# A change to a kernel

A Trainium2 kernel in Tile for eight cores. Each change is traced through the code before it is run; then its result is given, and at the end why.

## The inputs

From the reference program:

~~~python
D_MODEL = 1024
BATCH = 1
SEQ = 512
DEPTH = 1
PLE_DIM = 256
HEAD_DIM = 64
MOBA_HEADS = 8
MOBA_BLOCK = 256
MOBA_TOPK = 3
MOBA_Q_CHUNK = 32
NSA_HEADS = 8
NSA_KV_GROUPS = 2
NSA_HPG = NSA_HEADS // NSA_KV_GROUPS
NSA_CMP_LEN = 32
NSA_CMP_STRIDE = 16
NSA_CMP_HIDDEN = 2 * HEAD_DIM
NSA_SEL_BLOCK = 64
NSA_SEL_TOPN = 16
NSA_WINDOW = 512
NSA_Q_CHUNK = 64
WIN_Q_BLOCK = 128
REL_BUCKETS = 32
REL_MAX_DIST = 128
N_ATTN_HEADS = MOBA_HEADS + NSA_HEADS
MOBA_WIDTH = MOBA_HEADS * HEAD_DIM
NSA_WIDTH = NSA_HEADS * HEAD_DIM
NSA_KV_WIDTH = NSA_KV_GROUPS * HEAD_DIM
NSA_GATE_COLS = 3 * NSA_HEADS
MERGE_COLS = 2 * D_MODEL
IN_SIZES = (MOBA_WIDTH, MOBA_WIDTH, MOBA_WIDTH, NSA_WIDTH) + (NSA_KV_WIDTH,) * 6 + (NSA_GATE_COLS, MERGE_COLS)
IN_COLS = 3 * MOBA_WIDTH + NSA_WIDTH + 6 * NSA_KV_WIDTH + NSA_GATE_COLS + MERGE_COLS
D_FF = 128 * (-(-8 * D_MODEL // (3 * 128)))
CONV_W = 3
RMS_EPS = 1e-6
SCALE = HEAD_DIM ** -0.5
kernel_name = 'hybrid_moba_nsa_convffn_ple'
~~~

The reference program's inputs, by name, type and shape, before any split over the cores:

~~~text
x: bfloat16 [1, 512, 1024]
p: bfloat16 [1, 1, 512, 256]
rel_bias: bfloat16 [16, 32]
attn_norm: bfloat16 [1, 1024]
w_in: bfloat16 [1, 1024, 4888]
moba_q_gain: bfloat16 [1, 64]
moba_k_gain: bfloat16 [1, 64]
nsa_q_gain: bfloat16 [1, 64]
nsa_k_gain: bfloat16 [1, 3, 64]
cmp_pos_k: bfloat16 [1, 32, 64]
cmp_w1_k: bfloat16 [1, 2048, 128]
cmp_w2_k: bfloat16 [1, 128, 64]
cmp_pos_v: bfloat16 [1, 32, 64]
cmp_w1_v: bfloat16 [1, 2048, 128]
cmp_w2_v: bfloat16 [1, 128, 64]
w_br_moba: bfloat16 [1, 512, 1024]
w_br_nsa: bfloat16 [1, 512, 1024]
w_o: bfloat16 [1, 1024, 1024]
ffn_norm: bfloat16 [1, 1024]
w_up: bfloat16 [1, 1024, 5632]
conv_w: bfloat16 [1, 3, 5632]
conv_b: bfloat16 [1, 5632]
w_down: bfloat16 [1, 2816, 1024]
w_ple_gate: bfloat16 [1, 1024, 1024]
w_ple: bfloat16 [1, 256, 1024]
~~~

## The kernel

This version passes the check below. Parts that the changes do not touch are left out, as marked.

~~~python
import math
import ml_dtypes
import numpy as np
import concourse.bass as bass
from concourse import mybir
RG = [list(range(8))]
BF = mybir.dt.bfloat16
F16 = mybir.dt.float16
F32 = mybir.dt.float32
AF = mybir.ActivationFunctionType
ALU = mybir.AluOpType
AX = mybir.AxisListType
EPS = 1e-6
BIG = 1e30
def input_shard_spec():
    cores = ("core_a", "core_b", "hbm")
    return {"x": (None, cores, None), "p": (None, None, cores, None)}
def _bucket(d):
    n = np.maximum(d, 0)
    nf = np.maximum(n, 1).astype(np.float32)
    large = 16 + (
        np.log(nf / np.float32(16)).astype(np.float32)
        / np.float32(math.log(128 / 16))
        * np.float32(16)
    ).astype(np.int32)
    return np.where(n < 16, n, np.minimum(large, 31))
def _onehot():
    d = np.arange(113)
    b = _bucket(d)
    oh = np.zeros((32, 113), np.float32)
    oh[b, d] -= 1.0
    oh[31, :] += 1.0
    return np.concatenate([oh[:, ::-1], oh], 1)
ORDER = """
C0:P C1:P expA:A nA:D D0:P sqC:A K2a:D S9:P D1:P t9:D K2as:G e9:A T9:P V0:P
K2b:A p9:A K2bs:G glT:A S1:P ve0:A msC:P t1:D gps:P PV9:P hid:P lnC:A V1:P hsl:D
ge:A e1:A gate:D S10:P exC:A S4:P t10:D mg0:P ve1:A wT:D e10:A S7:P T10:P T1:P
t4:D p10:A mg1:P t7:D e4:A S2:P p1:D S8:P e7:A h1:D T4:P t2:D PV10:P V3:P
h2:G h3:G p4:D e2:A h4:D S6:P t8:D h5:G T7:P mg2:P ve3:A t6:D h6:A e8:A
p7:D h7:G T2:P e6:A PV7:P h8:D mg3:P p2:D S5:P h9:G mgc0:A T8:P kv:P t5:D
T6:P S3:P p6:A kraw:D mg4:P e5:A kcr:G t3:D mg5:P vce:A csq:D e3:A PV6:P T5:P
cms:P p8:D mg6:P cln:A T3:P cex:A PV8:P kcT:D S0:P p3:D sc:P n11:D t0:D ya1:A
n21:G V2:P c1:D e0:A c2:D c3:D mg7:P pc:A ve2:A S11:P pcp:P mgc1:A t11:D T0:P
pcT:D PV4:P e11:A PV3:P PV2:P p0:A ocm:P PV1:P p5:A d1:D PV0:P d2:D T11:P w0:P
d3:D n13:D p11:A PV5:P oc:D n23:G ya3:A PV11:P w1:P n12:D n10:D w2:P o13:D n22:G
ya2:A n20:G o11:D ya0:A w3:P o12:D w4:P y1:D y2:D w5:P y3:D w6:P o10:D yt3:P
yt1:P yt2:P y0:D w7:P yc1:A yt0:P yc0:D
"""
def kernel(tc, ins, outs):
    nc = tc.nc
    mm = nc.tensor.matmul
    tr = nc.tensor.transpose
    act = nc.scalar.activation
    ET = mybir.EngineType
    ident_np = np.eye(128, dtype=np.float32)
    blk = np.zeros((128, 128), np.float32)
    blk[:64, :64] = 1.0
    blk[64:, 64:] = 1.0
    c16 = nc.inline_tensor(np.concatenate([ident_np, blk, ident_np[::-1]], 1).astype(np.float16), name="c16")
    oh_d = nc.inline_tensor(_onehot().astype(ml_dtypes.bfloat16), name="oh_d")
    i24 = nc.inline_tensor(np.eye(24, dtype=np.float32).astype(np.float16), name="i24")
    NB = 1376
    with (
        tc.sbuf_pool(name="const", bufs=1) as C,
        tc.sbuf_pool(name="work", bufs=2) as W,
        tc.sbuf_pool(name="att", bufs=4) as A,
        tc.psum_pool(name="ps", bufs=1) as PS,
        tc.tile_pool(name="dram", bufs=1, space=bass.MemoryType.DRAM) as D,
        nc.allow_low_precision(reason="fp16/bf16 operands with fp32 accumulation"),
        nc.allow_non_contiguous_dma(reason="small strided parameter loads"),
    ):
        def bank(tag, shape, dt=F32):
            return PS.tile(shape, dt, tag=tag, name="bank_" + tag, bufs=2)
        sched = tc.manual_schedule(engines={ET.PE, ET.Activation, ET.DVE, ET.SP, ET.Pool})
        sched.__enter__()
        load = nc.sync.dma_start
        k16 = C.tile([128, 384], F16, name="k16")
        nc.scalar.dma_start(out=k16[:, 0:128], in_=c16[:, 0:128])
        id16 = k16[:, 0:128]
        blk16 = k16[:, 128:256]
        flip = k16[:, 256:384]
        xo = C.tile([64, 1024], BF, name="xo")
        load(out=xo[:], in_=ins["x"][0])
        rows = C.tile([8, 128], BF, name="rows")
        nc.scalar.dma_start(out=rows[:], in_=ins["attn_norm"][0].rearrange("(k p) -> k p", p=128))
        rbT = C.tile([32, 2, 8], BF, name="rbT")
        nc.scalar.dma_start(out=rbT[:], in_=ins["rel_bias"].rearrange("(a h) b -> b a h", a=2))
        oh = C.tile([32, 226], BF, name="oh")
        nc.scalar.dma_start(out=oh[:], in_=oh_d[:, :])
        nc.scalar.preload_act_table_set("natural_log_exp_and_others")
        rows2 = C.tile([20, 128], BF, name="rows2")
        nc.vector.memset(rows2[:], 0.0)
        vpid = nc.vector.partition_id()
        epst = C.tile([128, 1], F32, name="epst")
        nc.vector.memset(epst[:], EPS)
        ones = C.tile([128, 512], F16, name="ones")
        nc.vector.memset(ones[:], 1.0)
        ones16 = ones[:, 0:128]
        bsb = C.tile([2, NB], BF, name="bsb")
        nc.vector.memset(bsb[:, 0:143], 0.0)
        nc.vector.memset(bsb[:, 256:895], BIG)
        nc.vector.memset(bsb[:, 1008:NB], 0.0)
        pid = nc.sync.partition_id()
        gid = pid // 4
        qid = pid % 4
        ppid = nc.gpsimd.partition_id()
        apid = nc.scalar.partition_id()
        vq8 = (vpid % 4) * 8
        aq8 = (apid % 4) * 8
        vg4 = (vpid // 4) * 4
        win = ins["w_in"][0]
        winp = win.rearrange("(k p) n -> p k n", p=128)
        wm = C.tile([128, 8, 664], BF, name="wm", tag="s4")
        w1 = C.tile([128, 2, 4, 128], BF, name="w1")
        strip = C.tile([128, 2, 512], BF, name="strip")
        vext = C.tile([128, 3, 4, 65], F16, name="vext")
        vce = C.tile([31, 65], F16, name="vce")
        ub = [C.tile([128, 514], BF, name="ub%d" % i) for i in range(2)]
        sel = C.tile([24, 3], F16, name="sel")
        w2 = C.tile([128, 2, 64], BF, name="w2")
        def load_wm(items):
            for dst, off, own in items:
                load(
                    out=wm[:, :, dst : dst + 64],
                    in_=winp[:, :, off : off + 512][:, :, bass.ds((pid if own else gid) * 64, 64)],
                )
        load_wm([(0, 0, 1), (64, 1536, 1), (128, 512, 1), (192, 2304, 0)])
        nc.gpsimd.memset(strip[:, :, 0:256], 0.0)
        nc.gpsimd.memset(vext[:, :, :, 64:65], 1.0)
        nc.gpsimd.memset(vce[:, 64:65], 1.0)
        for u_ in ub:
            nc.gpsimd.memset(u_[:, 0:2], 0.0)
        sml = nc.gpsimd.dma_start
        sml(out=rows2[0:1, 0:64], in_=ins["moba_q_gain"][:, :])
        sml(out=rows2[0:1, 64:128], in_=ins["nsa_q_gain"][:, :])
        sml(out=rows2[2:3, 0:64], in_=ins["moba_k_gain"][:, :])
        sml(out=rows2[1:4, 64:128], in_=ins["nsa_k_gain"][0])
        sml(out=rows2[4:12, :], in_=ins["ffn_norm"][0].rearrange("(k p) -> k p", p=128))
        for s_, nm in enumerate(("cmp_pos_k", "cmp_pos_v")):
            sml(
                out=rows2[12 + 4 * s_ : 16 + 4 * s_, :],
                in_=ins[nm][0].rearrange("(i a) d -> i (a d)", a=2)[bass.ds((ppid % 4) * 4, 4), :],
            )
        bdr = D.tile([2, NB], BF, name="bdr")
        rv = C.tile([128, 2, 256], BF, name="rv", tag="m1")
        cbT = C.tile([31, 512], BF, name="cbT")
        wmg = C.tile([128, 8, 256], BF, name="wmg")
        wbr = C.tile([128, 2, 4, 1024], BF, name="wbr", tag="wbr")
        wo = C.tile([128, 8, 1024], BF, name="wo")
        wup = C.tile([128, 8, 2, 352], BF, name="wup")
        wdn = C.tile([128, 2, 1024], BF, name="wdn")
        wpl = C.tile([128, 2, 1024], BF, name="wpl")
        wpg = C.tile([128, 8, 1024], BF, name="wpg")
        def load_br():
            nc.vector.memset(wbr[0:1, 0, 0, 0:1], 0.0)
            for k in range(0, 4, 2):
                for a, nm in enumerate(("w_br_moba", "w_br_nsa")):
                    load(out=wbr[:, a, k : k + 2], in_=ins[nm][0].rearrange("(k p) n -> p k n", p=128)[:, k : k + 2])
            for k in range(0, 8, 2):
                load(out=wo[:, k : k + 2], in_=ins["w_o"][0].rearrange("(k p) n -> p k n", p=128)[:, k : k + 2])
        def load_up(part):
            up_src = ins["w_up"][0].rearrange("(k p) (a c) -> p k a c", p=128, a=2)
            for a, k in ((0, 0), (0, 4), (1, 0), (1, 4)):
                if (a + k == 5) == part:
                    load(out=wup[:, k : k + 4, a, :], in_=up_src[:, k : k + 4, a, bass.ds(pid * 352, 352)])
        def load_ffn():
            nc.vector.memset(wup[0:1, 4, 1, 0:1], 0.0)
            load_up(True)
            load(out=wpl[:], in_=ins["w_ple"][0].rearrange("(k p) n -> p k n", p=128))
            for i in range(2):
                load(out=wdn[:, i, :], in_=ins["w_down"][0, bass.ds(pid * 352 + i * 128, 128), :])
        def load_last():
            wdl = C.tile([96, 8, 1024], BF, name="wdl", tag="wbr")
            nc.vector.memset(wdl[0:1, 0, 0:1], 0.0)
            for r in range(0, 8, 4):
                load(out=wdl[:, r : r + 4], in_=ins["w_down"][0].rearrange("(r c) n -> c r n", c=352)[256:352, r : r + 4])
            st["wdl"] = wdl
        def load_ple():
            nc.vector.memset(wpg[0:1, 0, 0:1], 0.0)
            for k in range(0, 8, 2):
                load(out=wpg[:, k : k + 2], in_=ins["w_ple_gate"][0].rearrange("(k p) n -> p k n", p=128)[:, k : k + 2])
        po = C.tile([64, 256], BF, name="po")
        cwr = C.tile([4, 2, 352], BF, name="cwr")
        hT = C.tile([128, 2, 8, 256], F16, name="hT", tag="s2")
        gcol = C.tile([128, 28], F32, name="gcol")
        pos16 = C.tile([128, 8], F16, name="pos16")
        gq = C.tile([128, 1], F32, name="gq")
        def hk(k, r0=0, r1=8):
            return hT[:, k // 4, r0:r1, (k % 4) * 64 : (k % 4) * 64 + 64]
        tab = C.tile([32, 2], BF, name="tab")
        nc.vector.tensor_copy(tab[:].unsqueeze(2), rbT[:, :, bass.ds(vpid, 1)])
        def bias_row():
            bp = bank("c", [2, 226])
            mm(bp[:], lhsT=tab[:], rhs=oh[:], start=True, stop=True)
            nc.vector.tensor_copy(bsb[:, 143:256], bp[:, 0:113])
            nc.vector.tensor_copy(bsb[:, 895:1008], bp[:, 113:226])
# ... lines 197 to 210 left out
        def load_rest():
# ... lines 212 to 221 left out
            for s_, nm in enumerate(("cmp_w1_k", "cmp_w1_v")):
                load(out=w1[:, s_], in_=ins[nm][0].rearrange("(i p) h -> p i h", p=128)[:, bass.ds(qid * 4, 4), :])
            load(out=wmg[:], in_=winp[:, :, 2840:4888][:, :, bass.ds(pid * 256, 256)])
        def warm(n, tag):
            wps = bank(tag, [128, 512])
            for _ in range(n):
                mm(wps[:], lhsT=ones16, rhs=ones[:], start=True, stop=True)
        def proj(ps, c0, m, k0=0, k1=8):
            for k in range(k0, k1):
                mm(ps[0:m], lhsT=wm[:, k, c0 : c0 + m], rhs=hk(k), start=(k == 0), stop=(k == 7))
        def norm1(ps, lo):
            sq = W.tile([128, 512], F16, name="sq", tag="h1")
            act(sq[lo:], ps[lo:], AF.Square, scale=0.125)
            return sq
        def norm2(sq, lo, tag):
            ms = bank(tag, [128, 512])
            mm(ms[lo:], lhsT=blk16[lo:, lo:], rhs=sq[lo:], start=True, stop=True)
            return ms
        def norm2b(ms, lo):
            rsv = W.tile([128, 512], F32, name="rsv", tag="f0")
            act(rsv[lo:], ms[lo:], AF.Ln, bias=epst[lo:])
            act(rsv[lo:], rsv[lo:], AF.Exp, scale=-0.5)
            return rsv
        def norm3(ps, lo, gain, rsv, name):
            out = C.tile([128, 512], F16, name=name)
            nc.vector.scalar_tensor_tensor(
                out=out[lo:], in0=ps[lo:], scalar=gain[lo:], in1=rsv[lo:], op0=ALU.mult, op1=ALU.mult
            )
            return out
        warm(3, "b")
        rps = bank("c", [128, 8])
        mm(rps[:], lhsT=rows[:], rhs=id16[0:8, 0:8], start=True, stop=True)
        nc.vector.tensor_copy(gcol[:, 20:28], rps[:])
        xop = [bank("a", [128, 2, 2, 64]) for _ in range(2)]
        for j in range(4):
            for h in range(2):
                mm(xop[j // 2][:, j % 2, h], lhsT=xo[:, (h * 4 + j) * 128 : (h * 4 + j + 1) * 128], rhs=id16[0:64, 0:64], start=True, stop=True)
        xq = C.tile([128, 2, 2, 2, 64], BF, name="xq", tag="m2")
        xT = C.tile([128, 8, 64], F32, name="xT")
        xTv = xT[:].rearrange("p (h i j) f -> p i j h f", h=2, i=2)
        xg = C.tile([128, 8, 64], F32, name="xg", tag="m4")
        xgv = xg[:].rearrange("p (h i j) f -> p i j h f", h=2, i=2)
        gv = gcol[:, 20:28].rearrange("p (h i j) -> p i j h", h=2, i=2)
        def xgain(i):
            for j in range(2):
                nc.vector.tensor_tensor(
                    out=xgv[:, i, j], in0=xop[i][:, j], in1=gv[:, i, j].unsqueeze(2).to_broadcast([128, 2, 64]), op=ALU.mult
                )
# ... lines 270 to 279 left out
        r0 = C.tile([128, 64], F32, name="r0")
        act(r0[:], s0[:], AF.Ln, bias=epst[:])
        act(r0[:], r0[:], AF.Exp, scale=-0.5)
        hown = C.tile([128, 8, 64], F16, name="hown")
        with tc.collective(replica_groups=RG, shared_outs=[hT[:]], sems=2) as cc:
            for hh in range(2):
                hs_ = slice(hh * 4, hh * 4 + 4)
                nc.vector.tensor_tensor(out=hown[:, hs_], in0=xg[:, hs_], in1=r0[:].unsqueeze(1).to_broadcast([128, 4, 64]), op=ALU.mult)
                r = cc.sems[hh]
                inc = cc.remote_dma_broadcast_einops(
                    hT[:, hh], hown[:, hs_].rearrange("p k f -> p (k f)"), remote_sem=r, repeat="R p f -> S p R f"
                )
                cc.wait_inc(r, inc, acquire=[hT[:, hh]])
        hV = C.tile([128, 2, 4, 512], F16, name="hV", tag="s1")
        for t in range(4):
            for hh in range(2):
                nc.gpsimd.tensor_copy(
                    hV[:, hh, t].rearrange("p (k r f) -> p k r f", k=4, r=2),
                    hT[:, hh, 2 * t : 2 * t + 2].rearrange("p r (k f) -> p k r f", k=4),
# ... lines 299 to 314 left out
        rps2 = bank("c", [128, 20])
        mm(rps2[:], lhsT=rows2[:], rhs=id16[0:20, 0:20], start=True, stop=True)
        nc.vector.tensor_copy(gcol[:, 0:20], rps2[:])
        nc.vector.tensor_copy(pos16[:], rps2[:, 12:20])
        nc.vector.tensor_scalar(out=gq[:], in0=gcol[:, 0:1], scalar1=-0.125, scalar2=None, op0=ALU.mult)
        msA = norm2(sqA, 0, "c")
        rvp = [bank("ac"[h], [128, 256]) for h in range(2)]
        for h in range(2):
            mm(rvp[h][:], lhsT=flip, rhs=rv[:, h], start=True, stop=True)
        rsB = W.tile([128, 512], F32, name="rsv", tag="f0")
        rsA = W.tile([128, 512], F32, name="rsv", tag="f0")
        qT = C.tile([128, 512], F16, name="qT")
        kT = C.tile([128, 512], F16, name="kT")
        hi, lo = slice(384, 512), slice(0, 384)
        def normA(c):
            nc.vector.scalar_tensor_tensor(out=qT[:, c], in0=psA[:, c], scalar=gq[:], in1=rsA[:, c], op0=ALU.mult, op1=ALU.mult)
# ... lines 331 to 340 left out
        K2 = C.tile([128, 2, 488], F16, name="K2", tag="m3")
        psD = bank("d", [128, 512])
        glT = C.tile([24, 512], F16, name="glT")
        hsl = C.tile([128, 62], F32, name="hsl")
        wT = C.tile([128, 512], F16, name="wT")
        hrec = C.tile([128, 8, 62], F32, name="hrec", tag="m2")
        gate = C.tile([128, 3, 4], F32, name="gate")
        yt = C.tile([128, 4, 128], F16, name="yt")
        ynsa = C.tile([128, 4, 64], F32, name="ynsa")
        pcT = C.tile([31, 4, 128], F16, name="pcT")
        mgs = C.tile([128, 8, 2, 64], F16, name="mgs", tag="m4")
        mgr = C.tile([128, 8, 2, 64], F16, name="mgr")
        mg_ps = {}
        ATT = [(0, kT, 0), (64, kT, 1), (64, wT, 1)]
        units = [(qt, ai) for qt in (3, 2, 1, 0) for ai in range(3)]
        def mg_send():
            with tc.collective(replica_groups=RG, shared_outs=[mgr[:]], sems=1) as cc:
                (r,) = cc.sems
                inc = cc.remote_dma_broadcast_einops(
                    mgr[:].rearrange("p r a f -> p r (a f)"), mgs[:].rearrange("p r a f -> p r (a f)"),
                    remote_sem=r, rearrange="R p S f -> S p R f",
                )
                cc.wait_inc(r, inc, acquire=[mgr[:]])
        st = {}
        po_all = [bank("c", [128, 2, 3, 65]) for _ in range(2)]
        po_t = {qt: po_all[qt % 2][:, qt // 2] for qt in range(4)}
        tasks = {}
        def task(name, eng, fn, deps=(), take=(), give=(), tail=0.0, lag=0.0, at=0.0):
            tasks[name] = dict(eng=eng, fn=fn, deps=list(deps), take=take, give=give, tail=tail, lag=lag, at=at)
        def copy_on(e, out, in_):
            if e == "A":
                act(out, in_, AF.Copy)
            else:
                nc.vector.tensor_copy(out, in_)
        def f_projC(k0):
            return lambda e: proj(psC, 256, 128, k0, k0 + 4)
        def f_projD(k0):
            return lambda e: proj(psD, 384, 88, k0, k0 + 4)
# ... lines 379 to 382 left out
        def f_sqC(e):
            st["sqC"] = norm1(psC, 64)
        def f_msC(e):
            st["msC"] = norm2(st["sqC"], 64, "a")
        def f_lnC(e):
            st["rsC"] = W.tile([128, 512], F32, name="rsv", tag="f0")
            act(st["rsC"][64:], st["msC"][64:], AF.Ln, bias=epst[64:])
# ... lines 390 to 397 left out
        task("nA", {"D": 0.53}, lambda e: normA(lo), ["expA"], give=[("b", "psA")])
        task("psA", {"P": 0.001}, lambda e: None, take=["b"])
        task("psC", {"P": 0.001}, lambda e: None, take=["d"])
        task("psD", {"P": 0.001}, lambda e: None, take=["d"])
        for i, (n_, ps) in enumerate((("K2a", psC), ("K2b", psD))):
            task(n_, {"D": 0.58, "A": 0.48}, lambda e, i=i, ps=ps: copy_on(e, K2[0:64, i, :], ps[0:64, bass.ds(vq8 if e == "D" else aq8, 488)]),
                 ["sqC" if i == 0 else "D1"])
            task(n_ + "s", {"G": 0.53}, lambda e, i=i: nc.gpsimd.tensor_copy(K2[64:128, i, 0:487], K2[0:64, i, 1:488]), [n_])
        task("glT", {"A": 0.48, "D": 0.6}, lambda e: copy_on(e, glT[:], psD[64:88, :]), ["D1", "K2b"], give=[("d", "psD")])
        def f_val(t):
            def f(e):
                st["v", t] = bank("b", [128, 192])
                for k in range(8):
                    mm(st["v", t][:], lhsT=hV[:, k // 4, t, (k % 4) * 128 : (k % 4) * 128 + 128], rhs=wm[:, k, 472:664], start=(k == 0), stop=(k == 7))
            return f
# ... lines 413 to 416 left out
        def f_hid(e):
            hps = bank("b", [128, 2, 31])
            st["hps"] = hps
            for s_ in range(2):
                for i in range(4):
                    mm(hps[:, s_], lhsT=w1[:, s_, i, :], rhs=pos16[:, s_ * 4 + i : s_ * 4 + i + 1].to_broadcast([128, 31]), start=(i == 0), stop=False)
                for i in range(4):
                    mm(hps[:, s_], lhsT=w1[:, s_, i, :], rhs=K2[:, s_, 2 * i : 2 * i + 481 : 16], start=False, stop=(i == 3))
        def f_hsl(e):
            copy_on(e, hsl[:], st["hps"][:].rearrange("p a b -> p (a b)"))
            with tc.collective(replica_groups=RG, shared_outs=[hrec[:]], sems=1) as cc:
                (r,) = cc.sems
                inc = cc.remote_dma_broadcast_einops(hrec[:], hsl[:], remote_sem=r, repeat="R p f -> S p R f")
                cc.wait_inc(r, inc, acquire=[hrec[:]])
            load_br()
        task("hid", {"P": 0.35}, f_hid, ["K2as", "K2bs"], take=["b"], at=4.9)
        task("hsl", {"D": 0.14, "A": 0.13}, f_hsl, ["hid"], give=[("b", "hid")], lag=3.0)
        def f_S(u):
            def f(e):
                qt, ai = units[u]
                n = (qt + 1) * 128
                b, kt_, h = ATT[ai]
                st["s", u] = bank("a", [128, 512])
                mm(st["s", u][:, :n], lhsT=qT[b : b + 64, qt * 128 : (qt + 1) * 128], rhs=kt_[b : b + 64, 0:n], start=True, stop=True)
            return f
        def f_ttr(u):
            def f(e):
                qt, ai = units[u]
                n = (qt + 1) * 128
                cs = A.tile([128, 512], F32, name="cs")
                cm = A.tile([128, 1], F32, name="cm")
                nc.vector.tensor_tensor_reduce(
                    out=cs[:, :n], in0=st["s", u][:, :n], in1=strip[:, ATT[ai][2], 384 - qt * 128 : 512], scale=1.0, scalar=3e38,
                    op0=ALU.add, op1=ALU.min, accum_out=cm[:],
                )
                st["cs", u] = cs, cm
            return f
        def f_exp(u):
            def f(e):
                n = (units[u][0] + 1) * 128
                cs, cm = st["cs", u]
                st["pe", u] = A.tile([128, 512], F16, name="pe")
                act(st["pe", u][:, :n], cs[:, :n], AF.Exp, scale=-1.0, bias=cm[:])
            return f
        def f_T(u):
            def f(e):
                st["pt", u] = bank("b", [128, 4, 128], F16)
                for j in range(units[u][0] + 1):
                    tr(st["pt", u][:, j], st["pe", u][:, j * 128 : (j + 1) * 128], id16)
            return f
        def f_pts(u):
            def f(e):
                n = units[u][0] + 1
                st["pts", u] = A.tile([128, 4, 128], F16, name="pts")
                copy_on(e, st["pts", u][:, :n], st["pt", u][:, :n])
            return f
        def f_PV(u):
            def f(e):
                qt, ai = units[u]
                for j in range(qt + 1):
                    mm(po_t[qt][:, ai], lhsT=st["pts", u][:, j], rhs=vext[:, ai, j, :], start=(j == 0), stop=(j == qt))
            return f
        for u, (qt, ai) in enumerate(units):
            U = str(u)
            task("S" + U, {"P": 0.11 + 0.067 * (qt + 1)}, f_S(u), (["nA"] if qt < 3 else []) + (["wT"] if ai == 2 else []), take=["a"], at=1.9)
            task("t" + U, {"D": 0.07 + 0.134 * (qt + 1)}, f_ttr(u), ["S" + U], take=["cs"], give=[("a", "S" + U)])
            task("e" + U, {"A": 0.18 + 0.107 * (qt + 1)}, f_exp(u), ["t" + U], take=["pe"], give=[("cs", "t" + U)])
# ... lines 484 to 486 left out
        def f_gps(e):
            st["gps"] = bank("d", [128, 3, 4])
            for t in range(4):
                mm(st["gps"][:, :, t], lhsT=glT[:, t * 128 : (t + 1) * 128], rhs=sel[:], start=True, stop=True)
        ge = C.tile([128, 3, 4], F32, name="ge")
        def f_gate(e):
            nc.vector.tensor_scalar(out=ge[:], in0=ge[:], scalar1=1.0, scalar2=None, op0=ALU.add)
            nc.vector.reciprocal(gate[:], ge[:])
        task("gps", {"P": 0.13}, f_gps, ["glT"], take=["d"])
        task("ge", {"A": 0.07}, lambda e: act(ge[:], st["gps"][:], AF.Exp, scale=-1.0), ["gps"], give=[("d", "gps")])
        task("gate", {"D": 0.35}, f_gate, ["ge"])
        hx = C.tile([128, 2, 31], F32, name="hx")
        hz = C.tile([128, 2, 31], F32, name="hz")
        hid = C.tile([128, 2, 31], F16, name="hid")
        V = nc.vector
        on = {"D": nc.vector, "G": nc.gpsimd}
        task("h1", {"D": 0.33}, lambda e: V.tensor_reduce(
            out=hx[:].rearrange("p a b -> p (a b)"), in_=hrec[:, bass.ds(vg4, 4), :].rearrange("p r f -> p f r"), axis=AX.X, op=ALU.add), ["hsl"])
        task("h2", {"D": 0.14, "G": 0.22}, lambda e: on[e].tensor_tensor(out=hz[:], in0=hx[:], in1=hx[:], op=ALU.mult), ["h1"])
        task("h3", {"D": 0.1, "G": 0.18}, lambda e: on[e].tensor_scalar(out=hz[:], in0=hz[:], scalar1=0.044715, scalar2=1.0, op0=ALU.mult, op1=ALU.add), ["h2"])
        task("h4", {"D": 0.14}, lambda e: V.scalar_tensor_tensor(
            out=hz[:], in0=hz[:], scalar=-2.0 * math.sqrt(2.0 / math.pi), in1=hx[:], op0=ALU.mult, op1=ALU.mult), ["h3"])
        task("h5", {"D": 0.1, "G": 0.18}, lambda e: on[e].tensor_scalar(out=hz[:], in0=hz[:], scalar1=80.0, scalar2=None, op0=ALU.min), ["h4"])
        task("h6", {"A": 0.15}, lambda e: act(hz[:], hz[:], AF.Exp), ["h5"])
        task("h7", {"D": 0.1, "G": 0.18}, lambda e: on[e].tensor_scalar(out=hz[:], in0=hz[:], scalar1=1.0, scalar2=None, op0=ALU.add), ["h6"])
        task("h8", {"D": 0.46}, lambda e: V.reciprocal(hz[:], hz[:]), ["h7"])
        task("h9", {"D": 0.14, "G": 0.22}, lambda e: on[e].tensor_tensor(out=hid[:], in0=hx[:], in1=hz[:], op=ALU.mult), ["h8"])
        kraw = C.tile([128, 31], F32, name="kraw")
        csq = C.tile([128, 31], F16, name="csq")
        kcr = C.tile([128, 31], F32, name="kcr")
        crs = C.tile([128, 31], F32, name="crs")
        kcT = C.tile([128, 31], F16, name="kcT")
        def f_kv(e):
            st["kv"] = bank("d", [128, 96])
            mm(st["kv"][64:128, 0:31], lhsT=w2[:, 0], rhs=hid[:, 0], start=True, stop=True)
            mm(st["kv"][0:31, 32:96], lhsT=hid[:, 1], rhs=w2[:, 1], start=True, stop=True)
        def f_cms(e):
            st["cms"] = bank("d", [128, 32])
            mm(st["cms"][64:128, 0:31], lhsT=blk16[64:, 64:], rhs=csq[64:128], start=True, stop=True)
        def f_sc(e):
            sc = bank("d", [128, 4, 32])
            st["sc"] = sc
            for t in range(4):
                mm(sc[:, t, 0:31], lhsT=qT[64:128, t * 128 : (t + 1) * 128], rhs=kcT[64:128, :], start=True, stop=False)
                mm(sc[:, t, 0:31], lhsT=cbT[:, t * 128 : (t + 1) * 128], rhs=flip[0:31, 97:128], start=False, stop=True)
# ... lines 532 to 536 left out
        task("kcr", {"D": 0.15, "G": 0.23}, lambda e: on[e].tensor_scalar(
            out=kcr[64:128], in0=kraw[64:128], scalar1=gcol[64:128, 1:2], scalar2=None, op0=ALU.mult), ["kraw"])
        task("cms", {"P": 0.04}, f_cms, ["csq"], take=["d"])
        task("cln", {"A": 0.17}, lambda e: act(crs[64:128], st["cms"][64:128, 0:31], AF.Ln, bias=epst[64:128]), ["cms"], give=[("d", "cms")])
# ... lines 541 to 543 left out
        ccm = C.tile([128, 4], F32, name="ccm")
        cce = C.tile([128, 4, 31], F32, name="cce")
        pc = C.tile([128, 4, 31], F16, name="pc")
        denc = C.tile([128, 4], F32, name="denc")
        oc = C.tile([128, 4, 64], F32, name="oc")
        def f_pcp(e):
            st["pcp"] = bank("d", [31, 4, 128], F16)
            for t in range(4):
                tr(st["pcp"][:, t], pc[:, t], id16)
        def f_ocm(e):
            st["ocm"] = bank("d", [128, 4, 65])
            for t in range(4):
                mm(st["ocm"][:, t], lhsT=pcT[:, t], rhs=vce[:], start=True, stop=True)
        task("c1", {"D": 0.2}, lambda e: V.tensor_reduce(out=ccm[:], in_=st["sc"][:, :, 0:31], axis=AX.X, op=ALU.min), ["sc"])
        task("c2", {"D": 0.07, "G": 0.15}, lambda e: on[e].tensor_scalar(out=ccm[:], in0=ccm[:], scalar1=BIG * 0.1, scalar2=None, op0=ALU.min), ["c1"])
        task("c3", {"D": 0.2}, lambda e: V.tensor_tensor(
            out=cce[:], in0=st["sc"][:, :, 0:31], in1=ccm[:].unsqueeze(2).to_broadcast([128, 4, 31]), op=ALU.subtract), ["c2"], give=[("d", "sc")])
# ... lines 561 to 563 left out
        task("ocm", {"P": 0.2}, f_ocm, ["pcT", "vce"], take=["d"])
        task("d1", {"D": 0.07}, lambda e: V.tensor_scalar(out=denc[:], in0=st["ocm"][:, :, 64], scalar1=0.5, scalar2=None, op0=ALU.max), ["ocm"])
        task("d2", {"D": 0.1}, lambda e: V.reciprocal(denc[:], denc[:]), ["d1"])
        task("d3", {"D": 0.07, "G": 0.15}, lambda e: on[e].tensor_tensor(out=denc[:], in0=denc[:], in1=gate[:, 0, :], op=ALU.mult), ["d2", "gate"])
        task("oc", {"D": 0.34}, lambda e: V.tensor_tensor(
            out=oc[:], in0=st["ocm"][:, :, 0:64], in1=denc[:].unsqueeze(2).to_broadcast([128, 4, 64]), op=ALU.mult), ["d3"], give=[("d", "ocm")])
        yT = C.tile([128, 512], F16, name="yT")
        ypb = {}
        def f_ytr(qt):
            def f(e):
                g = min(qt, 1)
                if g not in ypb:
                    ypb[g] = bank("bd"[g], [128, 512], F16)
                tr(ypb[g][:, qt * 128 : (qt + 1) * 128], yt[:, qt], id16)
            return f
        for qt in range(4):
            Q = str(qt)
            us = [u for u, v in enumerate(units) if v[0] == qt]
            den = C.tile([128, 3], F32, name="den" + Q)
            o1 = C.tile([128, 64], F32, name="o1" + Q)
            pp_ = po_t[qt]
            task("n1" + Q, {"D": 0.09}, lambda e, den=den, pp_=pp_: V.reciprocal(den[:], pp_[:, :, 64]), ["PV%d" % u for u in us])
            task("n2" + Q, {"D": 0.07, "G": 0.15}, lambda e, den=den, qt=qt: on[e].tensor_tensor(
                out=den[:, 1:3], in0=den[:, 1:3], in1=gate[:, 1:3, qt], op=ALU.mult), ["n1" + Q, "gate"])
            task("ya" + Q, {"A": 0.2}, lambda e, den=den, pp_=pp_, qt=qt: act(yt[:, qt, 0:64], pp_[:, 0, 0:64], AF.Copy, scale=den[:, 0:1]), ["n1" + Q])
            task("o1" + Q, {"D": 0.2}, lambda e, den=den, pp_=pp_, qt=qt, o1=o1: V.scalar_tensor_tensor(
                out=o1[:], in0=pp_[:, 1, 0:64], scalar=den[:, 1:2], in1=oc[:, qt], op0=ALU.mult, op1=ALU.add), ["n2" + Q, "oc"])
            task("y" + Q, {"D": 0.2}, lambda e, den=den, pp_=pp_, qt=qt, o1=o1: V.scalar_tensor_tensor(
                out=yt[:, qt, 64:128], in0=pp_[:, 2, 0:64], scalar=den[:, 2:3], in1=o1[:], op0=ALU.mult, op1=ALU.add), ["o1" + Q])
            task("yt" + Q, {"P": 0.07}, f_ytr(qt), ["y" + Q, "ya" + Q], take=["b"] if qt == 0 else (["d"] if qt == 3 else []))
        tasks["yt2"]["deps"].append("yt3")
        tasks["yt1"]["deps"].append("yt3")
        task("yc1", {"A": 0.38, "D": 0.27}, lambda e: copy_on(e, yT[:, 128:512], ypb[1][:, 128:512]), ["yt1", "yt2", "yt3"], give=[("d", "yt3")], tail=0.0)
        task("yc0", {"D": 0.14, "A": 0.16}, lambda e: copy_on(e, yT[:, 0:128], ypb[0][:, 0:128]), ["yt0"], give=[("b", "yt0")])
        def f_mg(j):
            def f(e):
                for jj in range(2 * j, 2 * j + 2):
                    i, k = divmod(jj, 8)
                    if k == 0:
                        mg_ps[i] = bank("d", [128, 512])
                    mm(mg_ps[i][:], lhsT=wmg[:, k, i * 128 : (i + 1) * 128], rhs=hk(k), start=(k == 0), stop=(k == 7))
            return f
        def f_mgc(i):
            def f(e):
                copy_on(e, mgs[:, :, i, :], mg_ps[i][:].rearrange("p (s f) -> p s f", s=8))
                if i == 1:
                    mg_send()
                    nc.gpsimd.tensor_copy(wup[0:1, 0, 0, 0:1], mgs[0:1, 7, 1, 63:64])
                    load_up(False)
            return f
        for j in range(8):
            task("mg%d" % j, {"P": 0.53}, f_mg(j), (["mg%d" % (j - 1)] if j % 4 else (["mgc0"] if j else [])), take=["d"] if j % 4 == 0 else [], tail=1.2, at=6.4)
            if j % 4 == 3:
                task("mgc%d" % (j // 4), {"A": 0.48, "D": 0.6}, f_mgc(j // 4), ["mg%d" % j], give=[("d", "mg%d" % (j - 3))], tail=1.2)
        def f_warm(i):
            def f(e):
                if i == 0:
                    st["wps"] = bank("a", [128, 512])
                mm(st["wps"][:], lhsT=ones16, rhs=ones[:], start=True, stop=True)
            return f
        for i in range(8):
            task("w%d" % i, {"P": 0.28}, f_warm(i), ["T11", "w%d" % (i - 1)] if i else ["T11"], take=["a"] if i == 0 else [])
        for item in ORDER.split():
            n_, e_ = item.split(":")
            tasks[n_]["fn"](e_)
        yR = C.tile([128, 8, 64], F16, name="yR")
        with tc.collective(replica_groups=RG, shared_outs=[yR[:]], sems=1) as cc:
            (r,) = cc.sems
            inc = cc.remote_dma_broadcast_einops(
                yR[:], yT[:].rearrange("p (s f) -> p s f", s=8), remote_sem=r, rearrange="R p S f -> S p R f"
            )
            cc.wait_inc(r, inc, acquire=[yR[:]])
        cwp = bank("b", [128, 6, 4])
        TT = [(0, 0, 128), (1, 0, 128), (0, 128, 128), (1, 128, 128), (0, 256, 96), (1, 256, 96)]
        for i, (a, c0, m) in enumerate(TT):
            mm(cwp[0:m, i], lhsT=cwr[:, a, c0 : c0 + m], rhs=id16[0:4, 0:4], start=True, stop=True)
        cw = C.tile([128, 6, 4], F32, name="cw")
        nc.vector.tensor_copy(cw[:, 0:4], cwp[:, 0:4])
        nc.vector.tensor_copy(cw[0:96, 4:6], cwp[0:96, 4:6])
        ptp = bank("a", [128, 2, 64])
        for k in range(2):
            mm(ptp[:, k], lhsT=po[:, k * 128 : (k + 1) * 128], rhs=id16[0:64, 0:64], start=True, stop=True)
        pT = C.tile([128, 2, 64], BF, name="pT")
        nc.vector.tensor_copy(pT[:], ptp[:])
        nc.scalar.preload_act_table_set("gelu_apprx_tanh_and_others")
        warm(3, "d")
        thg = C.tile([128, 8, 2, 64], F16, name="thg", tag="m5")
        act(thg[:], mgr[:], AF.Tanh, scale=0.5)
        ya = C.tile([128, 4, 64], F16, name="ya")
        yb = C.tile([128, 4, 64], F16, name="yb")
        yRv = yR[:].rearrange("p (j e) f -> p j e f", e=2)
        nc.vector.tensor_copy(ya[0:64], yRv[0:64, :, 0])
        nc.vector.tensor_copy(ya[64:128], yRv[0:64, :, 1])
        nc.vector.tensor_copy(yb[0:64], yRv[64:128, :, 0])
        nc.vector.tensor_copy(yb[64:128], yRv[64:128, :, 1])
        load_ffn()
        nc.scalar.preload_act_table_set("natural_log_exp_and_others")
        tb = {}
        for hh in range(2):
            for a, yy in ((0, ya), (1, yb)):
                t_ = bank("ab"[a], [128, 4, 64])
                for n_ in range(4):
                    nn = hh * 4 + n_
                    for j in range(4):
                        mm(t_[:, n_], lhsT=wbr[:, a, j, nn * 128 : (nn + 1) * 128], rhs=yy[:, j], start=(j == 0), stop=(j == 3))
                tb[hh, a] = t_
        mT = C.tile([128, 8, 64], F16, name="mT")
        for hh in range(2):
            gab = []
            for a in range(2):
                g_ = C.tile([128, 4, 64], F16, name="gab%d%d" % (a, hh), tag=("m1", "m2", "m3", "gab")[hh * 2 + a])
                nc.vector.scalar_tensor_tensor(
                    out=g_[:], in0=thg[:, a * 4 + hh * 2 : a * 4 + hh * 2 + 2].rearrange("p r i f -> p (r i) f"),
                    scalar=1.0, in1=tb[hh, a][:], op0=ALU.add, op1=ALU.mult,
                )
                gab.append(g_)
            nc.vector.tensor_tensor(out=mT[:, hh * 4 : hh * 4 + 4], in0=gab[0][:], in1=gab[1][:], op=ALU.add)
        x1 = C.tile([128, 8, 64], F32, name="x1")
        x1q = C.tile([128, 8, 64], F16, name="x1q")
        x1g = C.tile([128, 8, 64], F32, name="x1g", tag="m4")
        s1 = bank("d", [128, 64])
        ops_ = [bank("cc"[hh], [128, 4, 64]) for hh in range(2)]
        for kh in range(2):
            for nn in range(8):
                for k in range(kh * 4, kh * 4 + 4):
                    mm(ops_[nn // 4][:, nn % 4], lhsT=wo[:, k, nn * 128 : (nn + 1) * 128], rhs=mT[:, k], start=(k == 0 and nn % 4 == 0), stop=(k == 7 and nn % 4 == 3))
        for hh in range(2):
            hs_ = slice(hh * 4, hh * 4 + 4)
            ops = ops_[hh]
            nc.vector.scalar_tensor_tensor(out=x1[:, hs_], in0=ops[:], scalar=0.5, in1=xT[:, hs_], op0=ALU.mult, op1=ALU.add)
            act(x1q[:, hs_], x1[:, hs_], AF.Square, scale=1.0 / 32)
            nc.vector.tensor_tensor(out=x1g[:, hs_], in0=x1[:, hs_], in1=gcol[:, 4 + hh * 4 : 8 + hh * 4].unsqueeze(2).to_broadcast([128, 4, 64]), op=ALU.mult)
        for k in range(8):
            mm(s1[:], lhsT=ones16, rhs=x1q[:, k], start=(k == 0), stop=(k == 7))
        r1 = C.tile([128, 64], F32, name="r1")
        act(r1[:], s1[:], AF.Ln, bias=epst[:])
        act(r1[:], r1[:], AF.Exp, scale=-0.5)
        h2 = C.tile([128, 8, 64], F16, name="h2")
        h2t = C.tile([128, 2, 8, 256], F16, name="h2t", tag="s1")
        h2a = [h2t[:, i] for i in range(2)]
        with tc.collective(replica_groups=RG, shared_outs=[h2t[:]], sems=2) as cc:
            for hh in range(2):
                hs_ = slice(hh * 4, hh * 4 + 4)
                nc.vector.tensor_tensor(out=h2[:, hs_], in0=x1g[:, hs_], in1=r1[:].unsqueeze(1).to_broadcast([128, 4, 64]), op=ALU.mult)
                r = cc.sems[hh]
                inc = cc.remote_dma_broadcast_einops(
                    h2a[hh], h2[:, hs_].rearrange("p k f -> p (k f)"), remote_sem=r, repeat="R p f -> S p R f"
                )
                cc.wait_inc(r, inc, acquire=[h2a[hh]])
        nc.scalar.preload_act_table_set("gelu_apprx_tanh_and_others")
        load_last()
        pps = bank("b", [128, 8, 64])
        for n_ in range(8):
            for k in range(2):
                mm(pps[:, n_], lhsT=wpl[:, k, n_ * 128 : (n_ + 1) * 128], rhs=pT[:, k], start=(k == 0), stop=(k == 1))
        ppT = C.tile([128, 8, 64], F32, name="ppT", tag="m5")
        nc.vector.tensor_scalar(out=ppT[:], in0=pps[:], scalar1=0.5, scalar2=None, op0=ALU.mult)
        warm(11, "d")
        gt = C.tile([128, 3, 512], BF, name="gt")
        pend = None
        dps = {}
        def down(n_):
            dps[n_] = bank("bd"[n_ % 2], [128, 512])
            for i in range(2):
                mm(dps[n_][:], lhsT=wdn[:, i, n_ * 128 : (n_ + 1) * 128], rhs=gt[:, i], start=(i == 0), stop=(i == 1))
        ups = {}
        def upmm(i, ks):
            a, c0, m = TT[i]
            if i not in ups:
                ups[i] = bank("a", [128, 512])
            for k in ks:
                mm(ups[i][0:m], lhsT=wup[:, k, a, c0 : c0 + m],
                   rhs=h2a[k // 4][:, :, (k % 4) * 64 : (k % 4) * 64 + 64], start=(k == 0), stop=(k == 7))
        for i, (a, c0, m) in enumerate(TT):
            if i == 0:
                upmm(0, range(4))
                upmm(1, range(4))
                upmm(0, range(4, 8))
                upmm(1, range(4, 8))
            elif i >= 2:
                upmm(i, range(8))
            up = ups[i]
            u = ub[i % 2]
            act(u[0:m, 2:514], up[0:m], AF.Copy)
            t0 = W.tile([128, 512], F32, name="t0", tag="f0")
            act(t0[0:m], up[0:m], AF.Identity, scale=cw[0:m, i, 2:3], bias=cw[0:m, i, 3:4])
            if pend is not None:
                pend()
                pend = None
            t1 = W.tile([128, 512], F32, name="t1", tag="f1")
            nc.vector.scalar_tensor_tensor(out=t1[0:m], in0=u[0:m, 1:513], scalar=cw[0:m, i, 1:2], in1=t0[0:m], op0=ALU.mult, op1=ALU.add)
            t2 = W.tile([128, 512], BF, name="t2%d" % a)
            nc.vector.scalar_tensor_tensor(out=t2[0:m], in0=u[0:m, 0:512], scalar=cw[0:m, i, 0:1], in1=t1[0:m], op0=ALU.mult, op1=ALU.add)
            if i == 0:
                load_ple()
            if a == 0:
                acts = W.tile([128, 512], BF, name="acts")
                def pend(acts=acts, t2=t2, m=m):
                    act(acts[0:m], t2[0:m], AF.Gelu_apprx_tanh)
            else:
                nc.vector.tensor_tensor(out=gt[0:m, i // 2], in0=acts[0:m], in1=t2[0:m], op=ALU.mult)
        part = C.tile([128, 4, 8, 2, 64], BF, name="part", tag="s3")
        recv = C.tile([128, 4, 8, 128], BF, name="recv", tag="s2")
        gR = C.tile([96, 8, 64], BF, name="gR")
        def devac(n_):
            o_ = part[:, n_ // 2, :, n_ % 2, :]
            i_ = dps[n_][:].rearrange("p (s f) -> p s f", s=8)
            if n_ in (3, 5, 7):
                nc.vector.tensor_copy(o_, i_)
            else:
                act(o_, i_, AF.Copy)
        with tc.collective(replica_groups=RG, shared_outs=[recv[:], gR[:]], sems=5) as cc:
            for n_ in range(8):
                down(n_)
                devac(n_)
                if n_ == 2:
                    inc = cc.remote_dma_broadcast_einops(
                        gR[:], gt[0:96, 2].rearrange("p (s f) -> p s f", s=8), remote_sem=cc.sems[4], rearrange="R p S f -> S p R f"
                    )
                    cc.wait_inc(cc.sems[4], inc, acquire=[gR[:]])
                if n_ % 2:
                    hh = n_ // 2
                    inc = cc.remote_dma_broadcast_einops(
                        recv[:, hh], part[:, hh].rearrange("p s n f -> p s (n f)"), remote_sem=cc.sems[hh],
                        rearrange="R p S f -> S p R f",
                    )
                    cc.wait_inc(cc.sems[hh], inc, acquire=[recv[:, hh]])
        warm(4, "c")
        x2b = C.tile([128, 8, 64], F16, name="x2b")
        x2 = C.tile([128, 8, 64], F32, name="x2", tag="m3")
        oall = C.tile([64, 4, 8, 256], BF, name="oall", tag="s4")
        ob = C.tile([64, 4, 256], BF, name="ob")
        gp_ = [bank("bbdd"[q], [128, 2, 64]) for q in range(4)]
        def gate_mm(q, ks):
            for n_ in range(2):
                nn = q * 2 + n_
                for k in ks:
                    mm(gp_[q][:, n_], lhsT=wpg[:, k, nn * 128 : (nn + 1) * 128], rhs=x2b[:, k], start=(k == 0 and n_ == 0), stop=(k == 7 and n_ == 1))
        s_ = [bank("ccaa"[q], [128, 2, 64]) for q in range(4)]
        wdl = st["wdl"]
        base = {}
        for q in range(2):
            hs_ = slice(q * 2, q * 2 + 2)
            base[q] = C.tile([128, 2, 64], F32, name="base%d" % q)
            nc.vector.tensor_reduce(
                out=base[q][:].rearrange("p n f -> p (n f)"), in_=recv[:, q].rearrange("p r f -> p f r"), axis=AX.X, op=ALU.add
            )
        for q in range(2):
            hs_ = slice(q * 2, q * 2 + 2)
            nc.vector.tensor_tensor(out=base[q][:], in0=base[q][:], in1=x1[:, hs_], op=ALU.add)
        for q in range(4):
            for n_ in range(2):
                nn = q * 2 + n_
                for rr in range(8):
                    mm(s_[q][:, n_], lhsT=wdl[:, rr, nn * 128 : (nn + 1) * 128], rhs=gR[:, rr],
                       start=(rr == 0 and n_ == 0), stop=(rr == 7 and n_ == 1 and q < 2))
        for q in (2, 3):
            for rr in range(8):
                mm(s_[q][:], lhsT=id16, rhs=recv[:, q, rr], start=False, stop=(rr == 7))
        for q in range(4):
            hs_ = slice(q * 2, q * 2 + 2)
            b_ = base[q][:] if q < 2 else x1[:, hs_]
            nc.vector.tensor_tensor(out=x2b[:, hs_], in0=s_[q][:], in1=b_, op=ALU.add)
            if q == 1:
                for qq in range(4):
                    gate_mm(qq, range(4))
        for q in range(4):
            hs_ = slice(q * 2, q * 2 + 2)
            b_ = base[q][:] if q < 2 else x1[:, hs_]
            nc.vector.tensor_tensor(out=x2[:, hs_], in0=s_[q][:], in1=b_, op=ALU.add)
        th_, x3_ = {}, {}
        def fin1(q):
            gate_mm(q, range(4, 8))
            th_[q] = W.tile([128, 2, 64], F32, name="th")
            act(th_[q][:], gp_[q][:], AF.Tanh, scale=0.5)
        def fin2(q):
            hs_ = slice(q * 2, q * 2 + 2)
            th = th_[q]
            nc.vector.scalar_tensor_tensor(out=th[:], in0=th[:], scalar=1.0, in1=ppT[:, hs_], op0=ALU.add, op1=ALU.mult)
            x3_[q] = W.tile([128, 2, 64], F16, name="x3")
            nc.vector.tensor_tensor(out=x3_[q][:], in0=th[:], in1=x2[:, hs_], op=ALU.add)
        with tc.collective(replica_groups=RG, shared_outs=[oall[:]], sems=4) as cc:
            def fin3(q):
                xp = bank("a", [64, 256], F16)
                for k in range(2):
                    tr(xp[:, k * 128 : (k + 1) * 128], x3_[q][:, k], id16)
                act(ob[:, q], xp[:], AF.Copy)
                inc = cc.remote_dma_broadcast_einops(oall[:, q], ob[:, q], remote_sem=cc.sems[q], repeat="R p f -> S p R f")
                cc.wait_inc(cc.sems[q], inc, acquire=[oall[:, q]])
            for i in range(6):
                if i < 4:
                    fin1(i)
                if i >= 2:
                    fin3(i - 2)
                if 1 <= i < 5:
                    fin2(i - 1)
        for q in range(4):
            nc.sync.dma_start(
                out=outs[0][0].rearrange("(r t) n -> t r n", r=8)[:, :, q * 256 : (q + 1) * 256], in_=oall[:, q]
            )
        sched.__exit__(None, None, None)
~~~

## The check

Each version is built for the chip and then run in the instruction-level simulator with its race detector on. The run must end, and the outputs must be finite and agree with the reference within bounds. A version can fail by a data race, a semaphore race, a deadlock, NaN or inf, wrong values, a read of memory that it has not written, or a refusal by the build. The simulator fills memory that was never written with NaN and refuses most reads of bytes that still belong to an earlier tile. Tile gives a tile its slot at its first write; tiles of one tag take their slots in the order in which the code first writes them, while other ready work may be reordered; a deadlock over slots is found when the kernel is built.

## Change 1, to the kernel above

~~~diff
--- before.py
+++ after.py
@@ -3,6 +3,7 @@
 import numpy as np
 import concourse.bass as bass
 from concourse import mybir
+from concourse.replica_groups import get_cc_xor_peer_info
 RG = [list(range(8))]
 BF = mybir.dt.bfloat16
 F16 = mybir.dt.float16
@@ -712,6 +713,9 @@
                 cc.wait_inc(r, inc, acquire=[h2a[hh]])
         nc.scalar.preload_act_table_set("gelu_apprx_tanh_and_others")
         load_last()
+        oall = C.tile([64, 4, 8, 256], BF, name="oall", tag="s4")
+        for q in range(4):
+            nc.gpsimd.memset(oall[:, q], 0.0)
         pps = bank("b", [128, 8, 64])
         for n_ in range(8):
             for k in range(2):
@@ -791,7 +795,6 @@
         warm(4, "c")
         x2b = C.tile([128, 8, 64], F16, name="x2b")
         x2 = C.tile([128, 8, 64], F32, name="x2", tag="m3")
-        oall = C.tile([64, 4, 8, 256], BF, name="oall", tag="s4")
         ob = C.tile([64, 4, 256], BF, name="ob")
         gp_ = [bank("bbdd"[q], [128, 2, 64]) for q in range(4)]
         def gate_mm(q, ks):
@@ -842,23 +845,39 @@
             nc.vector.scalar_tensor_tensor(out=th[:], in0=th[:], scalar=1.0, in1=ppT[:, hs_], op0=ALU.add, op1=ALU.mult)
             x3_[q] = W.tile([128, 2, 64], F16, name="x3")
             nc.vector.tensor_tensor(out=x3_[q][:], in0=th[:], in1=x2[:, hs_], op=ALU.add)
+        def fin3(q):
+            xp = bank("a", [64, 256], F16)
+            for k in range(2):
+                tr(xp[:, k * 128 : (k + 1) * 128], x3_[q][:, k], id16)
+            act(ob[:, q], xp[:], AF.Copy)
+        for i in range(6):
+            if i < 4:
+                fin1(i)
+            if i >= 2:
+                fin3(i - 2)
+            if 1 <= i < 5:
+                fin2(i - 1)
+        sched.__exit__(None, None, None)
         with tc.collective(replica_groups=RG, shared_outs=[oall[:]], sems=4) as cc:
-            def fin3(q):
-                xp = bank("a", [64, 256], F16)
-                for k in range(2):
-                    tr(xp[:, k * 128 : (k + 1) * 128], x3_[q][:, k], id16)
-                act(ob[:, q], xp[:], AF.Copy)
-                inc = cc.remote_dma_broadcast_einops(oall[:, q], ob[:, q], remote_sem=cc.sems[q], repeat="R p f -> S p R f")
-                cc.wait_inc(cc.sems[q], inc, acquire=[oall[:, q]])
-            for i in range(6):
-                if i < 4:
-                    fin1(i)
-                if i >= 2:
-                    fin3(i - 2)
-                if 1 <= i < 5:
-                    fin2(i - 1)
+            for arm in tc.SwitchCoreId([ET.Pool], n=128):
+                rank = arm.logical % 8
+                if rank:
+                    peer = get_cc_xor_peer_info(arm.logical, rank, node_id_4=arm.node_id_4)
+                    for q in range(4):
+                        cc.remote_dma(
+                            oall[:, q, rank], ob[:, q], remote_sem=cc.sems[q], pid=peer.peer_pid,
+                            routing_id=peer.peer_routing_id, dma_engine_mask=peer.peer_dma_mask,
+                        )
+                else:
+                    total = sum(
+                        bin(get_cc_xor_peer_info(arm.logical + r, r, node_id_4=arm.node_id_4).peer_dma_mask).count("1")
+                        for r in range(1, 8)
+                    )
+                    cc.wait_entry_barrier(synchronizes=[oall[:]])
+                    for q in range(4):
+                        cc.wait_inc(cc.sems[q], total, acquire=[oall[:, q]])
+        nc.sync.dma_start(out=outs[0][0, 0:64, :], in_=ob[:].rearrange("t q n -> t (q n)"))
         for q in range(4):
             nc.sync.dma_start(
-                out=outs[0][0].rearrange("(r t) n -> t r n", r=8)[:, :, q * 256 : (q + 1) * 256], in_=oall[:, q]
+                out=outs[0][0, 64:512].rearrange("(r t) n -> t r n", r=7)[:, :, q * 256 : (q + 1) * 256], in_=oall[:, q, 1:8]
             )
-        sched.__exit__(None, None, None)
~~~

### Trace

1. The diff, in order.
   - Import: `get_cc_xor_peer_info` is added.
   - After `load_last()`: `oall` (`[64, 4, 8, 256]` BF, tag `s4`) is declared earlier, and four `nc.gpsimd.memset(oall[:, q], 0.0)` are added.
   - The later declaration of `oall` is removed.
   - Tail: `fin3` loses its broadcast and `wait_inc`. The `fin` loop moves before the collective, and `sched.__exit__` moves between them.
   - Collective: eight-way broadcasts become per-core arms on Pool, using `cc.remote_dma` with `cc.sems[0..3]`.
   - Output: rows 0..63 come from `ob`, and rows 64..511 from `oall[:, q, 1:8]`.

2. Slot of `s4`. `wm` is `128 x 8 x 664` BF, 10,624 bytes per partition. `oall` is `4*8*256*2` = 16,384 bytes, the same tag and the same maximum as before. No space is added.
   Does the earlier first write collide with `wm`? The printed readers of `wm` are the projections and `f_val`, all inside `ORDER`, which is emitted before `load_last()`. The memset comes after them in code, so a release wait is available and no cycle appears. No other printed tile has tag `s4`.

3. Operands of the memset. Each writes `[64, 8, 256]` BF in SBUF from Pool. Pool may write SBUF, and no PSUM is involved. The four slices `q=0..3` cover all of `oall`, so no byte of it is left as NaN on any core.
   Pool's neighbours here are earlier sends and copies. The memset only delays work behind it on Pool.

4. The moved `fin` loop. Trip `i=0` runs `fin1(0)`. Trip `i=1` runs `fin1(1)`, `fin2(0)`. Trip `i=2` runs `fin1(2)`, `fin3(0)`, `fin2(1)`. Trip `i=5` runs `fin3(3)`.
   `x3_` rotates two slots. `x3_[2]` is written at `i=3` after `fin3(0)` at `i=2` and `fin3(1)` earlier in `i=3`, so the slot of `x3_[0]` has had its readers issued. Bank `a` rotates two slots, as `xp` is read by `act(ob[:, q], xp[:], AF.Copy)`. All four `ob[:, q]` are written before the collective. The order of `fin1`, `fin3` and `fin2` within the loop is unchanged.

5. The arms. `for arm in tc.SwitchCoreId([ET.Pool], n=128)` builds one arm for each possible logical id, and a core executes its own. `rank = arm.logical % 8` is therefore the position of the executing core, not a loop over peers.
   - Logical 0: `rank` 0, so the `else` branch runs. It sends nothing and waits.
   - Logical 1: `rank` 1. The peer is named by xor with 1, giving 0. It sends `ob[:, q]` into `oall[:, q, 1]`.
   - Logical 5: 5 xor 5 is 0, and it fills `oall[:, q, 5]`.
   - Logical 7: 7 xor 7 is 0, and it fills `oall[:, q, 7]`.
   So this is a gather onto core 0 alone. The removed broadcast with `repeat="R p f -> S p R f"` filled `oall` on all eight.

6. Shapes of the send. Source `ob[:, q]` is `[64, 256]`; destination `oall[:, q, rank]` is `[64, 256]`, 512 contiguous bytes per partition. Both have element dtype BF. Seven senders write seven distinct ranks, so no two destinations overlap.

7. Semaphore count. Could core 0 pass early? `total` sums the set bits of the masks for `(arm.logical + r, r)`, `r=1..7`, the same arguments each sender passes with its own logical id and rank. Each `q` has its own `cc.sems[q]`, and each sender makes one DMA per `q`. If each engine in the mask posts one increment, the wait needs every one, which agrees with the Trainium skill's DMA page: only the full count means all data landed. The helper's body is not printed, but the arguments match one for one.

8. Could a sender write core 0's `oall` before core 0's memset finishes? The receiver runs `cc.wait_entry_barrier(synchronizes=[oall[:]])`. The sender names no barrier explicitly; the collective's broadcasts in the passing version name none either, so the send may carry it. The Trainium skill does not say how this builder gates `remote_dma`. It stays a possible race, not an established one.

9. Waits removed. On cores 1..7 no `wait_inc` remains. Does anything there need one? No peer writes their `oall`, so local readers depend only on the memset. `ob` is read by the sends and by the output DMA and is not rewritten. No hang follows: nothing waits on a semaphore with no sender.

10. The output on core 0. `nc.sync.dma_start(out=outs[0][0, 0:64, :], in_=ob[:]...)` writes `t (q n)`, 1024 columns. The second form splits 448 rows as `r=7`, `t=64`, so `oall` rank 1 goes to rows 64..127 and rank 7 to rows 448..511. The destination `[t, 7, 256]` matches `oall[:, q, 1:8]`. Core 0 holds the complete result in token order.

11. The output on core 3. Rows 0..63 receive its own `ob`, which holds tokens 192..255 by the shard spec on `x`. Rows 64..511 receive `oall[:, q, 1:8]`, whose only writer on that core is `nc.gpsimd.memset(oall[:, q], 0.0)`. So the first 64 rows are the wrong tokens and the other 448 are zeros. The same holds for cores 1..7. In the version before, every core wrote all 512 rows from a full `oall`. The values are finite and the memset writes every byte of `oall`, so neither NaN nor an unwritten read arises.

12. Would a comparison see it? `input_shard_spec` gives layouts for `x` and `p` only, and the earlier kernel left the whole output on each core. A comparison over all cores meets zeros in most rows. One that takes core 0 alone would accept the gather. The zero fill and the careful arm code suggest an intended core-0 gather, not a stub.

13. Forecast. Wrong values rank first: they are certain on seven cores on every schedule, provided those outputs are compared. The unshown gating of the send against the memset ranks second, and a builder objection to the arms third. Failure by finite wrong values is the expected result, with a real chance of a pass if only core 0's output counts.

Verdict before the run: it gives wrong values (chance of passing: 38 in 100).

### Result

The version passed the check.

## Why change 1 passed

A near version read memory that it had not written, or went out of bounds:

~~~text
concourse.bass_interp.WorkerFailure: Worker process crashed during simulation: 3 (exit code 1), 6 (exit code 1), 8 (exit code 1)
Worker 3 raised RuntimeError: Attempt to read data for sbuf tensor oall_1182 (id: 181) accessed memory that's potentially conflicting with
- wm_139 (line 114, id: 15)
(The other workers' errors are in this exception's `raised`, and on stderr.)
~~~

From that version to this one:

~~~diff
--- before.py
+++ after.py
@@ -714,4 +714,7 @@
         nc.scalar.preload_act_table_set("gelu_apprx_tanh_and_others")
         load_last()
+        oall = C.tile([64, 4, 8, 256], BF, name="oall", tag="s4")
+        for q in range(4):
+            nc.gpsimd.memset(oall[:, q], 0.0)
         pps = bank("b", [128, 8, 64])
         for n_ in range(8):
@@ -793,5 +796,4 @@
         x2b = C.tile([128, 8, 64], F16, name="x2b")
         x2 = C.tile([128, 8, 64], F32, name="x2", tag="m3")
-        oall = C.tile([64, 4, 8, 256], BF, name="oall", tag="s4")
         ob = C.tile([64, 4, 256], BF, name="ob")
         gp_ = [bank("bbdd"[q], [128, 2, 64]) for q in range(4)]
~~~

On a core whose `rank` is not 0, the arm sends `ob[:, q]` away and nothing remote lands in its own `oall`. Yet after the join every core runs the output DMA with `in_=oall[:, q, 1:8]`. The riskiest place is therefore that local read. `nc.gpsimd.memset(oall[:, q], 0.0)`, for `q` 0 to 3, closes it: the four writes cover all 16,384 bytes per partition on 64 partitions and give `oall` the slot that `wm` held under tag `s4`.

The near version differs only in lacking these writes and declaring `oall` later. Its message names a read of `oall_1182` conflicting with `wm_139`. The instruction is not named, but that output DMA is the only read of `oall` in the code. The deciding rule is the checker's: bytes still belonging to an earlier tile may not be read. The kernel before the change was protected by the broadcast, which filled `oall` on all eight cores.

On core 0, `wait_inc` with `total` gates the reads after the join, and the run found no race between memset and incoming sends.

Seven cores output zeros in 448 rows, so the pass implies, though no message states it, that the comparison does not require the full result on every core. A chip was not run.

The trace in hindsight. Step 13 and the verdict went wrong. Step 11 correctly found zeros on cores 1 to 7, but step 13 called wrong values "certain on seven cores" and ranked them first on the assumption that those outputs are compared. Step 12 had already left open which cores are compared and had named a core-0 gather as the likely intent. The printed hints pointed to core 0: ranks 1 to 7 map to rows 64 to 511, which is right only there, and zeros are deliberately placed elsewhere. The check's text says only "the outputs", so the code alone could not prove it.

Step 11's remark that no unwritten read arises is right, and steps 3 and 11 trace it to the memset, though neither names the rule on bytes of an earlier tile. Step 9's claim that local readers on the sender cores depend only on the memset is false: their reads of `oall` come after the join and wait for the largest count over the arms. They do not hang, because the join pads the other arms up to it. The move of `sched.__exit__` was listed in step 1 and never tested. Step 8's possible race is not present in the passing run.

To carry over. When a broadcast becomes a gather to one core, find what writes the receive buffer on every core that still reads it, and settle which cores' outputs are compared before calling the other cores' values wrong.
